# A change to a kernel

A Trainium2 kernel in raw Bass. Each change is traced through the code before it is run; then its result is given, and at the end why.

## The inputs

From the reference program:

~~~python
D_MODEL = 1024
BATCH = 1
SEQ = 512
DEPTH = 1
GRID_W = 64
NA_HEADS = 8
NA_HEAD_DIM = 64
NA_WIDTH = NA_HEADS * NA_HEAD_DIM
WIN_H_MAX = 8
WIN_W = 16
GLA_HEADS = 4
GLA_DK = 64
GLA_DV = 128
GLA_KEY_WIDTH = GLA_HEADS * GLA_DK
GLA_VAL_WIDTH = GLA_HEADS * GLA_DV
GLA_GATE_RANK = 16
GLA_GATE_NORMALIZER = 16.0
GLA_CHUNK = 64
MIX_WIDTH = NA_WIDTH + GLA_VAL_WIDTH
IN_SIZES = (NA_WIDTH, NA_WIDTH, NA_WIDTH, GLA_KEY_WIDTH, GLA_KEY_WIDTH, GLA_VAL_WIDTH, GLA_VAL_WIDTH, GLA_GATE_RANK, GLA_GATE_RANK)
IN_PROJ_WIDTH = sum(IN_SIZES)
N_GROUPS = 4
EXPERTS_PER_GROUP = 8
N_EXPERTS = N_GROUPS * EXPERTS_PER_GROUP
TOP_K_IN_GROUP = 2
D_FF_EXPERT = 512
RMS_EPS = 1e-6
kernel_name = 'hybrid_na_gla_hiermoe_encoder'
_drawn_inputs = setup_inputs
def setup_inputs(seed: int = 0) -> dict:
    key = jax.random.key(seed)
    ks = jax.random.split(key, 20)
    nrm = lambda k, shape, scale: jax.random.normal(k, shape, jnp.float32) * scale
    L = DEPTH
    return {
        'x': nrm(ks[0], (BATCH, SEQ, D_MODEL), 1.0),
        'norm_mix_g': 1.0 + nrm(ks[1], (L, D_MODEL), 0.01),
        'w_in': nrm(ks[2], (L, D_MODEL, IN_PROJ_WIDTH), D_MODEL ** -0.5),
        'w_g2_f': nrm(ks[3], (L, GLA_GATE_RANK, GLA_KEY_WIDTH), GLA_GATE_RANK ** -0.5),
        'b_g_f': nrm(ks[4], (L, GLA_KEY_WIDTH), 0.1),
        'w_g2_b': nrm(ks[5], (L, GLA_GATE_RANK, GLA_KEY_WIDTH), GLA_GATE_RANK ** -0.5),
        'b_g_b': nrm(ks[6], (L, GLA_KEY_WIDTH), 0.1),
        'gla_norm_g': 1.0 + nrm(ks[7], (L, GLA_DV), 0.01),
        'rpb': nrm(ks[8], (L, NA_HEADS, 2 * WIN_H_MAX - 1, 2 * WIN_W - 1), 0.02),
        'w_out': nrm(ks[9], (L, MIX_WIDTH, D_MODEL), MIX_WIDTH ** -0.5),
        'norm_ffn_g': 1.0 + nrm(ks[10], (L, D_MODEL), 0.01),
        'w_grp': nrm(ks[11], (L, D_MODEL, N_GROUPS), D_MODEL ** -0.5),
        'b_grp': nrm(ks[12], (L, N_GROUPS), 0.01),
        'w_exp': nrm(ks[13], (L, D_MODEL, N_EXPERTS), D_MODEL ** -0.5),
        'b_exp': nrm(ks[14], (L, N_EXPERTS), 0.01),
        'w_gate': nrm(ks[15], (L, N_EXPERTS, D_MODEL, D_FF_EXPERT), D_MODEL ** -0.5),
        'w_up': nrm(ks[16], (L, N_EXPERTS, D_MODEL, D_FF_EXPERT), D_MODEL ** -0.5),
        'w_down': nrm(ks[17], (L, N_EXPERTS, D_FF_EXPERT, D_MODEL), D_FF_EXPERT ** -0.5),
        'final_norm_g': 1.0 + nrm(ks[18], (D_MODEL,), 0.01),
    }
def setup_inputs(seed=0):
    import zlib
    import numpy as np
    out = dict(_drawn_inputs(seed))
    spreads = {}
    factors = {'norm_mix_g': 2.865,
     'b_g_f': 2.755,
     'gla_norm_g': 6.659,
     'rpb': 8.0,
     'norm_ffn_g': 3.817,
     'b_grp': 5.223,
     'b_exp': 5.499,
     'final_norm_g': 5.814}
    for name, (base, spread) in spreads.items():
        noise = np.random.default_rng([zlib.crc32(name.encode()), seed]).standard_normal(out[name].shape)
        drawn = base * np.exp(spread * noise) if base else spread * noise
        out[name] = __import__('jax').numpy.asarray(drawn.astype(out[name].dtype))
    for name, factor in factors.items():
        out[name] = (out[name] * factor).astype(out[name].dtype)
    return out
~~~

## The kernel

This version passes the check below. Parts that the changes do not touch are left out, as marked.

~~~python
from contextlib import ExitStack
import concourse.bass as bass
from concourse import mybir
ALU = mybir.AluOpType
ACT = mybir.ActivationFunctionType
AX = mybir.AxisListType
F32 = mybir.dt.float32
BF16 = mybir.dt.bfloat16
U32 = mybir.dt.uint32
I32 = mybir.dt.int32
P = 128
D = 1024
T = 512
TT = T // P
KC = D // P
# ... lines 16 to 21 left out
BLOCKS = GRID_W // BLK_W
# ... lines 23 to 34 left out
GROUPS, PER_GROUP = 4, 8
EXPERTS = GROUPS * PER_GROUP
FF = 512
FC = FF // P
SLOTS = 64
# ... lines 40 to 42 left out
LAST = EXPERTS - 1
PAIRED = EXPERTS // 2
SINGLY = 2
# ... lines 46 to 51 left out
LG = 8 + EXPERTS
UNIT_BANKS = 2
GV_UNITS = range(1, 5)
X_PIECES = [(0, 1), (1, 2), (2, 4), (4, 8)]
W_PIECES = [(4, 6), (6, 8)]
EARLY_K = 4
WARM_UP = 9
LR_TURN = 3
GLA_BANK = [0] * 6 + [2, 3]
GATE_BANK, HIDDEN_BANK, ROW_BANK = 0, 4, [3, 7]
MIXED = 1
Y_BANK = [7, 1]
SHARE_BANK = [1, 2, 6, 3, 7, 5, 0, 4]
IN_NQ, IN_NK, IN_NV, IN_GQK, IN_GV, IN_GR, IN_LR = 0, 512, 1024, 1536, 2048, 2560, 3072
def unit_bank(n):
    return 2 + n - GV_UNITS[0] if n in GV_UNITS else n % UNIT_BANKS
def landed(e, each, of_3):
    return sum(of_3 if n == 3 else each(n) for n in range(e % SETS, e + 1, SETS))
def first_half_landed(e):
    return landed(e, lambda n: 0 if n in JOINED else 16, 64)
def second_half_landed(e):
    return landed(e, lambda n: 16, 32)
def down_landed(e):
    return landed(e, lambda n: 0 if n in WHOLE else 48 if n == 2 else 16, 16)
def down_bank(e):
    return HIDDEN_BANK if e == LAST else 5
# ... lines 78 to 84 stand in the diff
    return int(kib * 256)
def mixer_and_moe(nc, x, x_T, rpb, w_in, w_g2, b_g, gla_g, g_mix, w_out, g_ffn_T, w_r, b_r, w_all, g_fin,
                  c_small, c_mask, c_scan, c_tok, out, limit=SLOTS):
    with ExitStack() as ctx:
        arena = ctx.enter_context(nc.sbuf_tensor("arena", [P, words(219)], F32))
        pbank = [ctx.enter_context(nc.psum_tensor(f"bank{i}", [P, 512], F32)) for i in range(8)]
        upper_b = ctx.enter_context(nc.sbuf_tensor("upper_b", [P, P], BF16))
        ones_b = ctx.enter_context(nc.sbuf_tensor("ones_b", [P, P], BF16))
        both_b = ctx.enter_context(nc.sbuf_tensor("both_b", [P, TT, EXPERTS], BF16))
        y_tok = nc.dram_tensor("y_tok", [2 * T * 2, D // 2], F32).ap()
        def sem(name):
            return ctx.enter_context(nc.semaphore(name))
# ... lines 97 to 138 left out
        x1 = at(144, TT, D)
# ... lines 140 to 145 left out
        h2_part = [[at(179 + 6 * t + 2 * i, D // 2).bitcast(BF16).rearrange("p (k q) -> p k q", k=KC) for i in range(3)]
# ... lines 147 to 161 left out
        ident, upper, causal, iota, iota1 = take(128), take(128), take(64), take(SLOTS), take(SLOTS)
        gmix, bg = take(8), take(4)
        b_r_sb = take(LG)
        gffn = take(KC)
        ssq, root, rstd = take(TT), take(TT), take(TT)
        dec = take(4 * NCH).rearrange("p (m n) -> p m n", m=4)
        oss, oroot, orstd = (take(16).rearrange("p (t h) -> p t h", t=TT) for _ in range(3))
        nmax, psum_, rsum = (take(32).rearrange("p (u h) -> p u h", h=2) for _ in range(3))
# ... lines 170 to 188 left out
        lg, lg_in = rtake(TT, LG), rtake(TT, EXPERTS)
# ... lines 190 to 194 left out
        hot = [at(217 + 0.5 * k, TT * EXPERTS // 2).bitcast(BF16).rearrange("p (t e) -> p t e", t=TT) for k in range(2)]
        rank = rtake(TT, 2)
        prod = at(214, TT, EXPERTS)
        code = at(216.5, TT, EXPERTS)
        xT = at(203, KC, 2 * SLOTS)
        hidT = at(207, 2, 2, SLOTS)
        hid = [at(208 + i, 256) for i in range(RING)]
        y_sb = [at(210 + 2 * i, 512) for i in range(RING)]
        pick = at(214, TT * SLOTS).bitcast(BF16).rearrange("p (t s) -> p t s", t=TT)
        pick_0 = at(215, TT * SLOTS // 2).bitcast(BF16).rearrange("p (t s) -> p t s", t=TT)
# ... lines 205 to 219 left out
        row_lo, row_hi = tok_c[:, 0:TT].unsqueeze(2), tok_c[:, TT:2 * TT].unsqueeze(2)
        row_odd, half_col = tok_c[:, 2 * TT:2 * TT + 1], tok_c[:, 2 * TT + 1:]
        later = extra[:, 80:84].unsqueeze(2)
        sooner = extra[:, 84:88].unsqueeze(2)
        page = extra[:, 88:96].rearrange("p (t k) -> p t k", k=2)
        by_slot = [at(207 + 0.5 * k, TT * SLOTS // 2).bitcast(BF16).rearrange("p (t s) -> p t s", t=TT) for k in range(2)]
        by_expert = [at(208 + 1.25 * k, TT * 5 * EXPERTS // 2).bitcast(BF16).rearrange("p (t a e) -> p t a e", t=TT, a=5)
                     for k in range(2)]
        rstd_slot = extra[:, 112:112 + EXPERTS]
# ... lines 229 to 237 left out
        g_cw = at(138, TT, EXPERTS)
# ... lines 239 to 247 left out
        sumsq_done, ms_done, root_done, rstd_done = sem("sumsq_done"), sem("ms_done"), sem("root_done"), sem("rstd_done")
# ... lines 249 to 267 left out
        wo_done, x1_done = sem("wo_done"), sem("x1_done")
        x2g_done, res_act = sem("x2g_done"), sem("res_act")
        lg_evicted, gu_half_done = sem("lg_evicted"), sem("gu_half_done")
        hi_done, rest_done, mid_done, parts_done = sem("hi_done"), sem("rest_done"), sem("mid_done"), sem("parts_done")
        h2T_done, h2T_act, h2T_vec, lg_done = sem("h2T_done"), sem("h2T_act"), sem("h2T_vec"), sem("lg_done")
# ... lines 273 to 280 left out
        xt_done, xt_evicted, gu_done, sil_done = sem("xt_done"), sem("xt_evicted"), sem("gu_done"), sem("sil_done")
# ... lines 282 to 302 left out
        def x1_by_chunk(t):
            return x1[:, t].rearrange("p (k q) -> p k q", k=KC)
        halves = [slice(0, KC // 2), slice(KC // 2, KC)]
# ... lines 306 to 310 left out
        def _(sp):
# ... lines 312 to 317 left out
            for t in range(TT):
                sp.dma_start(x1[:, t], x_d[t]).then_inc(x_in_sb[t], 16)
# ... lines 320 to 331 left out
            sp.dma_start(gla_gb, gla_g.broadcast_to((P, DV))).then_inc(late_in, 16)
            sp.dma_start(b_r_sb, b_r.broadcast_to((P, LG))).then_inc(late_in, 16)
            sp.dma_start(tok_c, c_tok).then_inc(late_in, 16)
            for g in range(3, 7):
                sp.wait_ge(unit_done, 1 + 4 * (g - 2))
                sp.dma_start(w_buf[groups[g][1]], win_d[:, :, groups[g][2]:groups[g][2] + 512]).then_inc(win_in[g], 16)
                if g == 4:
                    sp.wait_ge(st_zero, 1)
                    zeros = st[:, 0:D // P].rearrange("p a b -> p (a b)").unsqueeze(1).broadcast_to((P, TT, D))
# ... lines 341 to 348 left out
            sp.dma_start(gffn, g_ffn_T).then_inc(g2_in, 16)
# ... lines 350 to 375 left out
            load_half(1, 1)
            load_d(1)
            load_half(2, 0)
            def quarter_of_3(q):
                return slice(q * half_row // 2, (q + 1) * half_row // 2)
            sp.dma_start(flat_half(3, 1)[:, quarter_of_3(1)], half_d(3, 1)[:, quarter_of_3(1)]).then_inc(w2nd_in[3], 16)
# ... lines 382 to 388 stand in the diff
            load_over_residual(0)
            load_over_residual(1)
            sp.wait_ge(wo_done, 2 * TT)
            load_half(2, 1)
            sp.dma_start(flat_half(3, 1)[:, quarter_of_3(0)], half_d(3, 1)[:, quarter_of_3(0)]).then_inc(w2nd_in[3], 16)
            load_over_residual(2)
            load_over_residual(3)
            sp.wait_ge(lg_done, TT)
# ... lines 397 to 424 left out
            sp.wait_ge(d_done, EXPERTS - 2)
            sp.dma_start(gfb, g_fin.broadcast_to((P, D))).then_inc(gf_in, 16)
# ... lines 427 to 433 left out
            with sp.If(general > limit):
                sp.wait_ge(d_done, EXPERTS)
                with sp.Fori(0, EXPERTS) as e:
# ... lines 437 to 452 left out
        def _(pe):
# ... lines 454 to 494 left out
            for _ in range(WARM_UP):
# ... lines 496 to 522 left out
            for m in range(4):
                if m >= 2:
                    pe.wait_ge(k_rows_done, m - 1)
                for t in range(TT):
                    mm = pe.transpose(pbank[6 + m % 2][:, t * P:(t + 1) * P], k_dec[:, m, t * P:(t + 1) * P], ident)
# ... lines 528 to 596 left out
            def na_scores(i):
                pair, b = divmod(i, BLOCKS)
                if i >= 2:
                    pe.wait_ge(s_added, 2 * (i - 1))
                for par in range(2):
                    rows = slice(64 * par, 64 * par + 64)
                    k0 = KEY_START[b] * ROWS
                    mm = pe.matmul(pbank[2 + 2 * (i % 2) + par][:, 0:NKEY], na_q[rows, pair, b * P:(b + 1) * P],
                                   na_k[rows, pair, k0:k0 + NKEY], start=True, stop=True)
# ... lines 606 to 614 left out
            for h in range(GLA_HEADS):
                if h >= 2:
                    pe.wait_ge(yg_evicted, h - 1)
                for t in range(TT):
                    mm = pe.transpose(pbank[6 + h % 2][:, t * P:(t + 1) * P], o_rows[:, t, h * DV:(h + 1) * DV], ident)
# ... lines 620 to 641 left out
            for i in range(2, NU + 4):
# ... lines 643 to 646 left out
                if 0 <= i - 2 < NU:
# ... lines 648 to 651 left out
                    for par in range(2):
                        for c in range(2):
                            a = 2 * par + c
                            mm = pe.transpose(pbank[6][:, a * P:(a + 1) * P],
                                              probs[u % 4][:, par, c * P:(c + 1) * P], ident)
                    mm.then_inc(pT_done, 1)
                if 0 <= i - 3 < NU:
                    u = i - 3
                    pair, b = divmod(u, BLOCKS)
# ... lines 661 to 663 left out
                    if b == 0 and pair >= 2:
                        pe.wait_ge(yn_evicted, pair - 1)
                    v0 = KEY_START[b] * ROWS // 64
                    for c in range(2):
                        for par in range(2):
                            h = 2 * pair + par
                            mm = pe.matmul(pbank[Y_BANK[pair % 2]][64 * par:64 * par + 64, b * P:(b + 1) * P],
                                           na_v[:, v0 + 2 * c, h * NA_DIM:(h + 1) * NA_DIM], probsT[u % 2][:, 2 * par + c],
                                           start=(c == 0), stop=(c == 1))
# ... lines 673 to 685 stand in the diff
                    pe.wait_ge(h2T_act, t)
                    pe.wait_ge(h2T_vec, t)
# ... lines 688 to 709 stand in the diff
                for half in range(2):
                    out_proj(t, half)
            x1_T(0)
            out_proj(2, 0)
            pe.wait_ge(router_ready, 3)
            router(0)
            x1_T(1)
            out_proj(2, 1)
# ... lines 718 to 724 stand in the diff
                pe.wait_ge(both_done, min(t1, TT))
                for t in range(t0, t1):
                    for s in range(min(t + 1, TT)):
                        mm = pe.matmul(rank_bank(t)[:, t * EXPERTS:(t + 1) * EXPERTS], (upper_b if s == t else ones_b)[:],
                                       both_b[:, s], start=(s == 0), stop=(s == min(t, TT - 1)))
                mm.then_inc(rank_mm_done, 1)
# ... lines 731 to 742 stand in the diff
                for t in range(t0, t1):
                    for k in range(KC // 2):
                        for i in range(3):
                            mm = pe.matmul(pbank[ROW_BANK[half]][:, k * P:k * P + n], h2_part[t][i][:, KC // 2 * half + k],
                                           pick[:, t, 0:n], start=(t == 0 and k == 0 and i == 0),
                                           stop=(t == TT - 1 and k == KC // 2 - 1 and i == 2))
                if t1 == TT:
                    mm.then_inc(xt_done, 1)
            def rows_of_one(e, t0, t1):
                pe.wait_ge(picked, (e + 1) // 2)
                cols = slice((e - 1) % 2 * SLOTS, (e - 1) % 2 * SLOTS + SLOTS)
                for t in range(t0, t1):
                    for k in range(KC):
                        for i in range(3):
                            mm = pe.matmul(pbank[ROW_BANK[e % 2]][:, k * SLOTS:(k + 1) * SLOTS], h2_part[t][i][:, k],
                                           pick[:, t, cols], start=(t == 0 and k == 0 and i == 0),
                                           stop=(t == TT - 1 and k == KC - 1 and i == 2))
                if t1 == TT:
                    mm.then_inc(xt_done, 1)
            def last_hot_T():
                pe.wait_ge(picked, PAIRED + 1)
                for t in range(TT):
                    mm = pe.transpose(pbank[ROW_BANK[1]][:, t * P:(t + 1) * P], last_hot[:, t], ident)
                mm.then_inc(xt_done, 1)
            def residual_rows(t, half):
                for i in range(3):
                    pe.matmul(pbank[SHARE_BANK[2 * t + half]][:], ident_b,
                              h2_part[t][i][:, halves[half]].rearrange("p k q -> p (k q)"), start=(i == 0), stop=False)
            def gate_up(e):
                if LAST - 3 <= e < LAST:
                    residual_rows((e - LAST + 3) // 2, (e - LAST + 3) % 2)
                pe.wait_ge(xt_evicted, rows_ready(e, 0))
                if e in JOINED:
                    pe.wait_ge(w2nd_in[e % SETS], second_half_landed(e))
                elif e < LAST:
# ... lines 778 to 784 stand in the diff
                    if e == LAST and k == 2:
                        pe.wait_ge(xt_evicted, rows_ready(e, 1))
                        residual_rows(1, 1)
                    if e == LAST and k == 4:
                        last_hot_T()
                    if e == LAST and k == 6:
# ... lines 791 to 794 left out
                    for half in range(2):
                        cols = slice(half * 256, (half + 1) * 256)
                        both = pbank[GATE_BANK][64 * half:64 * half + 64, :].rearrange("p (g f) -> p g f", g=2)
                        mm = pe.matmul(both, xT[:, k, rows], gate_and_up(e, k)[:, :, cols], start=(k == 0), stop=(k == KC - 1))
# ... lines 799 to 801 left out
            def hidden_T(e):
                pe.wait_ge(hid_done, e + 1)
                pe.nop(nofuse=True)
                for cc in range(2):
                    mm = pe.transpose(pbank[4][:, cc * P:(cc + 1) * P], hid[e % RING][:, cc:256:2], ident)
# ... lines 807 to 819 left out
            def destinations():
                pe.wait_ge(rows_split, 1)
                for k in range(2):
                    for t in range(TT):
                        for half in range(2):
                            mm = pe.matmul(pbank[6][64 * half:64 * half + 64, 0:5 * EXPERTS], by_slot[k][:, t],
                                           by_expert[k][:, t].rearrange("p a e -> p (a e)"),
                                           start=(k == 0 and t == 0), stop=(k == 1 and t == TT - 1))
# ... lines 828 to 845 stand in the diff
                pe.wait_ge(pages_in[t], 32)
                for half in range(2):
                    mm = pe.matmul(pbank[SHARE_BANK[2 * t + half]][:], later_diag[:, t], got[1][:, t, half * 512:(half + 1) * 512],
                                   start=False, stop=complete)
                    if complete:
                        mm.then_inc(share_done, 1)
# ... lines 852 to 858 left out
            for e in range(EXPERTS):
# ... lines 860 to 862 left out
                pair, half = (e + 1) // 2, (e + 1) % 2
                if e == 2 * SINGLY:
                    pick_rows(pair, 0, 0, TT)
                if e < 2 * SINGLY:
                    rows_of_one(e + 1, 0, TT - 1)
                elif e < LAST:
                    pick_rows(pair, half, 0, TT - 1)
# ... lines 870 to 875 left out
                if e < 2 * SINGLY:
                    rows_of_one(e + 1, TT - 1, TT)
                elif e < LAST:
                    pick_rows(pair, half, TT - 1, TT)
                down(e)
            later_rows(0, False)
            pe.wait_ge(y_evicted, EXPERTS)
# ... lines 883 to 891 left out
            with pe.If(general > limit):
                for t in range(TT):
                    for g in range(2):
                        if 2 * t + g >= 1:
                            pe.wait_ge(a_copied, 2 * t + g)
                        for k in range(4):
                            for i in range(3):
                                mm = pe.matmul(pbank[0][:, k * P:(k + 1) * P], h2_part[t][i][:, 4 * g + k], ident_b,
# ... lines 900 to 902 left out
                with pe.Fori(0, EXPERTS) as e:
                    pe.wait_ge(a_w, 48 * e + 48)
                    for t in range(TT):
# ... lines 906 to 913 left out
                        for k in range(FC):
                            mm = pe.transpose(pbank[3][:, k * P:(k + 1) * P], g_hid[:, ff_chunk(k)], ident)
# ... lines 916 to 924 left out
        def _(act):
            def scaled_copy(dst, src, scale):
                return nc.scalar.activation(dst, src, ACT.Identity, scale=scale)
            for t in range(TT):
                act.wait_ge(x_in_sb[t], 16)
                nc.scalar.activation(junk[:, t], x1[:, t], ACT.Square, accum_out=ssq[:, t:t + 1]).then_inc(sumsq_done, 1)
# ... lines 931 to 946 left out
            act.wait_ge(rstd_done, TT)
# ... lines 948 to 1022 left out
            for i in range(2, NU + 4):
# ... lines 1024 to 1031 left out
                if i >= 4 and (i - 4) % BLOCKS == BLOCKS - 1:
                    pair = (i - 4) // BLOCKS
                    act.wait_ge(pv_done, i - 3)
                    nc.scalar.copy(yT[:, pair].rearrange("p (r w) -> p w r", w=GRID_W),
                                   pbank[Y_BANK[pair % 2]][:].rearrange("p (w r) -> p w r", r=ROWS)).then_inc(yn_evicted, 1)
            def square(t, half):
                act.wait_ge(x1_done, 2 * t + half + 1)
                act.wait_ge(sumsq_done, TT + 2 * t + half)
                nc.scalar.activation(junk2, x1[:, t, half * 512:(half + 1) * 512], ACT.Square, scale=D ** -0.5,
                                     accum_out=ssq2[:, t, half:half + 1]).then_inc(sumsq_done, 1)
            def square_root(t):
                act.wait_ge(ms_done, TT + t + 1)
                nc.scalar.activation(root2[:, t:t + 1], ssq2[:, t, 0:1], ACT.Sqrt).then_inc(root_done, 1)
            def x1_T_evict(t):
                act.wait_ge(h2T_done, t + 1)
                if t >= 2:
                    act.wait_ge(lg_done, t - 1)
                nc.scalar.copy(hT2[t % 2][:, 0:4].rearrange("p a b -> p (a b)"), pbank[4][:]).then_inc(h2T_act, 1)
            def hi(t, half):
                act.wait_ge(x1_done, 2 * t + half + 1)
                nc.scalar.copy(h2_part[t][0][:, halves[half]], x1_by_chunk(t)[:, halves[half]]).then_inc(hi_done, 1)
            def mid(t, half):
                act.wait_ge(rest_done, 2 * t + half + 1)
                nc.scalar.copy(h2_part[t][1][:, halves[half]], rest2[t % 2][:, halves[half]]).then_inc(mid_done, 1)
# ... lines 1056 to 1061 left out
            square_root(0)
# ... lines 1063 to 1066 left out
            x1_T_evict(0)
            square(1, 1)
            mid(1, 1)
            square_root(1)
            hi(2, 0)
            square(2, 0)
            mid(2, 0)
            x1_T_evict(1)
            hi(2, 1)
            square(2, 1)
            mid(2, 1)
            square_root(2)
            x1_T_evict(2)
# ... lines 1080 to 1090 stand in the diff
            nc.scalar.activation(eexp, ediff, ACT.Exp).then_inc(cexp_done, 1)
            nc.scalar.activation(oroot[:, 0, 0:1], oss[:, 0, 0:1], ACT.Silu)
            def silu(e):
                act.wait_ge(gu_done, e + 1)
                if e == 0:
                    act.wait_ge(rows_joined, 1)
                nc.scalar.activation(hid[e % RING], pbank[GATE_BANK][:, 0:256], ACT.Silu,
                                     scale=rstd_slot[:, e:e + 1]).then_inc(sil_done, 1)
            def hidden_T_evict(e):
                act.wait_ge(ht_done, e + 1)
# ... lines 1101 to 1107 stand in the diff
            act.wait_ge(most_done, 1)
            general = act.value_load(most[0:1, 0:1], min_val=0, max_val=T)
            with act.If(general > limit):
                for c in range(2 * TT):
                    act.wait_ge(a_T, c + 1)
                    for j in range(4):
                        k = 4 * (c % 2) + j
                        m = scaled_copy(g_hT[c // 2][:, k], pbank[0][:, j * P:(j + 1) * P], gffn[:, k:k + 1])
                    m.then_inc(a_copied, 1)
                with act.Fori(0, EXPERTS) as e:
# ... lines 1118 to 1124 left out
            for t in range(TT):
# ... lines 1126 to 1129 left out
                if t >= 1:
                    act.wait_ge(rstd_done, 2 * TT + t)
# ... lines 1132 to 1134 left out
        def _(dve):
            def tt(out_, a, b, op):
                return nc.vector.tensor_tensor(out_, a, b, op)
# ... lines 1138 to 1144 left out
            for t in range(TT):
# ... lines 1146 to 1148 left out
                nc.vector.reciprocal(rstd[:, t:t + 1], root[:, t:t + 1]).then_inc(rstd_done, 1)
                dve.wait_ge(rstd_done, t + 1)
                nc.vector.tensor_scalar(rstd_diag[:, t], ident, rstd[:, t:t + 1], None, ALU.mult).then_inc(diag_done, 1)
# ... lines 1152 to 1169 left out
            def spread(v, d, i):
                return v[:, d * half:(d + 1) * half, i:i + 1].broadcast_to((P, half, CHUNK))
# ... lines 1172 to 1177 left out
            def same_dirs(v):
                return v.rearrange("p m t -> p (m t)").unsqueeze(1).broadcast_to((P, 2, HP * T))
# ... lines 1180 to 1188 left out
            for t in range(TT):
# ... lines 1190 to 1196 left out
                gain = gla_gb.unsqueeze(1).broadcast_to((P, GLA_HEADS, DV))
# ... lines 1198 to 1200 left out
            for par in range(2):
                for c in range(2):
                    cm = causal[64 * c:64 * c + 64].bitcast(U32).unsqueeze(1).broadcast_to((64, 8, CHUNK))
# ... lines 1204 to 1242 left out
            nc.vector.tensor_copy(upper_b[:], upper).then_inc(router_ready, 1)
            nc.vector.memset(ones_b[:], 1.0).then_inc(router_ready, 1)
            dve.wait_ge(g2_in, 32)
            tt(wr_sb, wr_sb, gffn.unsqueeze(2).broadcast_to((P, KC, LG)), ALU.mult).then_inc(router_ready, 1)
            dve.wait_ge(bias_done, 3 * NA_HEADS)
            def scale_probs(u):
# ... lines 1249 to 1251 left out
                tt(probs[u % 4], probs[u % 4], rsum[:, u].unsqueeze(2).broadcast_to((P, 2, NKEY)), ALU.mult).then_inc(p_scaled, 1)
            for i in range(NU + 5):
# ... lines 1254 to 1258 left out
                if i % 2 == 0 and i >= 6:
                    j = i // 2 - 3
                    dve.wait_ge(og_done, j + 1)
                    xv = x1[:, j // 2, (j % 2) * 512:(j % 2 + 1) * 512]
                    tt(xv, xv, pbank[GLA_BANK[j]][:], ALU.add).then_inc(og_added, 1)
                if i < NU:
                    pair, b = divmod(i, BLOCKS)
# ... lines 1266 to 1268 left out
                    for par in range(2):
                        tt(probs[i % 4][:, par], pbank[2 + 2 * (i % 2) + par][:, 0:NKEY], bias[:, 2 * pair + par, BIAS_VAR[b]],
# ... lines 1271 to 1273 left out
                if 1 <= i <= NU and i != 2:
                    scale_probs(i - 1)
            n_step = [0]
            def then(ins):
                n_step[0] += 1
                ins.then_inc(route_step, 1)
                dve.wait_ge(route_step, n_step[0])
            def route_groups(t0, t1):
                dve.wait_ge(lg_done, t1)
                for t in range(t0, t1):
                    nc.vector.scalar_tensor_tensor(lg[:, t], pbank[6 + t % 2][:, 0:LG], rstd2[:, t:t + 1], b_r_sb, ALU.mult,
                                                   ALU.add).then_inc(lg_evicted, 1)
                dve.wait_ge(lg_evicted, t1)
                for t in range(t0, t1):
                    m = nc.vector.max(gtop[:, t], lg[:, t, 0:8])
                then(m)
                for t in range(t0, t1):
                    m = nc.vector.max_index(itop8[:, t], gtop[:, t], lg[:, t, 0:8])
                then(m)
            def route_experts(t0, t1):
                n = t1 - t0
                ts = slice(t0, t1)
                then(tt(gout[:, ts], iota[:, 0:GROUPS].unsqueeze(1).broadcast_to((P, n, GROUPS)),
                        itop8[:, ts, 0:1].broadcast_to((P, n, GROUPS)), ALU.not_equal))
                for t in range(t0, t1):
                    m = nc.vector.scalar_tensor_tensor(lg_in[:, t].rearrange("p (g e) -> p g e", g=GROUPS),
                                                       gout[:, t].unsqueeze(2).broadcast_to((P, GROUPS, PER_GROUP)), LOWEST,
                                                       lg[:, t, 8:].rearrange("p (g e) -> p g e", g=GROUPS), ALU.mult, ALU.add)
                then(m)
                for t in range(t0, t1):
                    m = nc.vector.max(etop[:, t], lg_in[:, t])
                then(m)
                for t in range(t0, t1):
                    m = nc.vector.max_index(eidx[:, t], etop[:, t], lg_in[:, t])
                then(m)
                for k in range(2):
                    m = tt(hot[k][:, ts], iota[:, 0:EXPERTS].unsqueeze(1).broadcast_to((P, n, EXPERTS)),
                           eidx[:, ts, k:k + 1].broadcast_to((P, n, EXPERTS)), ALU.is_equal)
                then(m)
                tt(both_b[:, ts], hot[0][:, ts], hot[1][:, ts], ALU.add).then_inc(both_done, n)
            def first_slots(t0, t1):
                n = t1 - t0
                ts = slice(t0, t1)
                dve.wait_ge(rank_mm_done, max(t1 - 1, 1))
                incl = pbank[2 if t1 < TT else 1][:, 0:TT * EXPERTS].rearrange("p (t e) -> p t e", e=EXPERTS)
                then(tt(code[:, ts], incl[:, ts], both_b[:, ts], ALU.mult))
                tt(pick_0[:, ts], iota1.unsqueeze(1).broadcast_to((P, n, SLOTS)), code[:, ts, 0:1].broadcast_to((P, n, SLOTS)),
                   ALU.is_equal).then_inc(first_picked, 1)
            def split_rstd():
                tt(gexp, lg[:, :, 0:GROUPS], gtop[:, :, 0:1].broadcast_to((P, TT, GROUPS)), ALU.subtract).then_inc(cdiff_done, 1)
                tt(ediff, etop[:, :, 1:2], etop[:, :, 0:1], ALU.subtract).then_inc(cdiff_done, 1)
                then(nc.vector.tensor_copy(rstd_part[0], rstd2))
                then(tt(rstd_rest[0], rstd2, rstd_part[0], ALU.subtract))
                then(nc.vector.tensor_copy(rstd_part[1], rstd_rest[0]))
                then(tt(rstd_rest[1], rstd_rest[0], rstd_part[1], ALU.subtract))
                then(nc.vector.tensor_copy(rstd_part[2], rstd_rest[1]))
                then(nc.vector.tensor_copy(eid, eidx[:, :, 0:2]))
            dve.wait_ge(og_added, 2 * TT)
            def residual(t, half):
                dve.wait_ge(wo_done, 2 * t + half + 1)
                xv = x1[:, t, half * 512:(half + 1) * 512]
                tt(xv, xv, pbank[2 * (t % 2) + half][:], ALU.add).then_inc(x1_done, 1)
            def mean_square(t):
                dve.wait_ge(sumsq_done, TT + 2 * (t + 1))
                nc.vector.scalar_tensor_tensor(ssq2[:, t, 0:1], ssq2[:, t, 0:1], EPS, ssq2[:, t, 1:2], ALU.add,
                                               ALU.add).then_inc(ms_done, 1)
            def inverse_root(t):
# ... lines 1341 to 1347 stand in the diff
            def rest(t, half):
                dve.wait_ge(hi_done, 2 * t + half + 1)
                if t >= 2:
                    dve.wait_ge(parts_done, 2 * (t - 2) + half + 1)
                tt(rest2[t % 2][:, halves[half]], x1_by_chunk(t)[:, halves[half]], h2_part[t][0][:, halves[half]],
                   ALU.subtract).then_inc(rest_done, 1)
# ... lines 1354 to 1362 left out
            x1_T_evict(0)
# ... lines 1364 to 1368 left out
            x1_T_evict(1)
            residual(2, 1)
            rest(2, 1)
            route_groups(0, 2)
            mean_square(2)
            route_experts(0, 2)
            residual(3, 0)
# ... lines 1376 to 1394 stand in the diff
                    m = nc.vector.tensor_tensor(pick[:, :, i * SLOTS:(i + 1) * SLOTS],
                                                iota1.unsqueeze(1).broadcast_to((P, TT, SLOTS)),
                                                code[:, :, e:e + 1].broadcast_to((P, TT, SLOTS)), ALU.is_equal)
                m.then_inc(picked, 1)
            def slots_and_weights():
                for k in range(2):
                    then(tt(prod, hot[k], code, ALU.mult))
                    then(nc.vector.tensor_reduce(rank[:, :, k:k + 1], prod, AX.X, ALU.add))
                for k in range(2):
                    tt(by_slot[k], iota1.unsqueeze(1).broadcast_to((P, TT, SLOTS)),
                       rank[:, :, k:k + 1].broadcast_to((P, TT, SLOTS)), ALU.is_equal)
                    for i in range(3):
                        tt(by_expert[k][:, :, 2 + i], hot[k], rstd_part[i].unsqueeze(2).broadcast_to((P, TT, EXPERTS)), ALU.mult)
# ... lines 1408 to 1412 left out
                for k in range(2):
                    m = tt(by_expert[k][:, :, 0], hot[k], page[:, :, k:k + 1].broadcast_to((P, TT, EXPERTS)), ALU.mult)
                m.then_inc(rows_split, 1)
                dve.wait_ge(rank_mm_done, 4)
                nc.vector.tensor_reduce(most, pbank[1][:, TT * EXPERTS:(TT + 1) * EXPERTS], AX.X, ALU.max).then_inc(most_done, 1)
            def weights():
                dve.wait_ge(cexp_done, 1)
                then(nc.vector.tensor_reduce(gsum, gexp, AX.X, ALU.add))
                dve.wait_ge(cexp_done, 2)
                then(nc.vector.tensor_scalar(eden, eexp, 1.0, None, ALU.add))
                then(tt(eden, eden, gsum, ALU.mult))
                then(nc.vector.reciprocal(comb[:, :, 0:1], eden))
                then(tt(comb[:, :, 1:2], comb[:, :, 0:1], eexp, ALU.mult))
                tt(part, comb, later.broadcast_to((P, TT, 2)), ALU.mult)
# ... lines 1427 to 1448 stand in the diff
                dve.wait_ge(sil_done, e + 1)
                nc.vector.scalar_tensor_tensor(hid[e % RING], pbank[GATE_BANK][:, 256:512], rstd_slot[:, e:e + 1], hid[e % RING],
                                               ALU.mult, ALU.mult).then_inc(hid_done, 1)
            def y_evict(e):
                dve.wait_ge(d_done, e + 1)
                if e >= RING:
                    dve.wait_ge(y_stored[e % RING], 16 * (e // RING))
                nc.vector.tensor_copy(y_sb[e % RING], pbank[down_bank(e)][:]).then_inc(y_evicted, 1)
            def last_one_hots():
                slots_twice = iota1.unsqueeze(1).broadcast_to((P, 2, SLOTS))
                for t in range(TT):
                    w = comb_by[:, t, 1:2]
                    nc.vector.tensor_scalar(later_diag[:, t], ident, w, None, ALU.mult)
                    m = nc.vector.scalar_tensor_tensor(last_hot[:, t].rearrange("p (h s) -> p h s", h=2), slots_twice,
# ... lines 1463 to 1469 stand in the diff
            def join_destinations():
                dve.wait_ge(rows_summed, 1)
                nc.vector.tensor_reduce(rstd_slot, pbank[6][:, 2 * EXPERTS:5 * EXPERTS].rearrange("p (i e) -> p e i", i=3), AX.X,
                                        ALU.add).then_inc(rows_joined, 1)
                nc.vector.scalar_tensor_tensor(tab_f, pbank[6][:, 0:EXPERTS], 256.0, half_col.broadcast_to((P, EXPERTS)),
                                               ALU.mult, ALU.add).then_inc(rows_joined, 1)
                dve.wait_ge(rows_joined, 2)
                tt(tab_f, tab_f, pbank[6][:, EXPERTS:2 * EXPERTS], ALU.add).then_inc(rows_joined, 1)
# ... lines 1478 to 1480 left out
            for e in range(EXPERTS):
# ... lines 1482 to 1484 left out
                if e < 2 * SINGLY:
# ... lines 1486 to 1496 left out
            def final_root(t):
                dve.wait_ge(root_done, 2 * TT + t + 1)
                nc.vector.reciprocal(rstd3[:, t:t + 1], root3[:, t:t + 1]).then_inc(rstd_done, 1)
            def last_tile():
# ... lines 1501 to 1503 left out
                dve.wait_ge(rstd_done, 3 * TT)
# ... lines 1505 to 1511 left out
            with dve.If(general > limit):
                dve.wait_ge(d_done, EXPERTS)
                for t in range(TT):
                    x2_by_chunk = x2[:, t].rearrange("p (k q) -> p k q", k=KC)
                    nc.vector.tensor_scalar(g_cw[:, t], hot[0][:, t], comb[:, t, 0:1], None, ALU.mult).then_inc(a_cw, 1)
                    tt(x2_by_chunk, h2_part[t][0], h2_part[t][1], ALU.add).then_inc(a_cw, 1)
# ... lines 1518 to 1520 left out
                    tt(x2_by_chunk, x2_by_chunk, h2_part[t][2], ALU.add).then_inc(a_cw, 1)
                dve.wait_ge(a_cw, 4 * TT)
                nc.vector.tensor_copy(x2[:, 0, 0:1], x2[:, 0, 0:1]).then_inc(a_acc, 1)
                with dve.Fori(0, EXPERTS) as e:
# ... lines 1525 to 1537 left out
                dve.wait_ge(a_acc, 2 * TT * EXPERTS + 1)
# ... lines 1539 to 1574 left out
        def _(pool):
# ... lines 1576 to 1591 left out
            keys = gk.rearrange("p m t -> p (m t)").unsqueeze(1).broadcast_to((P, 2, HP * T))
# ... lines 1593 to 1603 left out
            for t in range(TT):
                for half in range(2):
                    pool.wait_ge(mid_done, 2 * t + half + 1)
                    nc.gpsimd.tensor_tensor(h2_part[t][2][:, halves[half]], rest2[t % 2][:, halves[half]],
                                            h2_part[t][1][:, halves[half]], ALU.subtract).then_inc(parts_done, 1)
            last_row = EXPERTS * SLOTS - 1
# ... lines 1610 to 1618 left out
def constants():
# ... lines 1620 to 1625 left out
    c[:, 320:384] = np.arange(SLOTS)
    c[:, 384:448] = np.arange(1, SLOTS + 1)
# ... lines 1628 to 1639 left out
    tok[:, 2 * TT + 1] = 4 * T + (np.arange(P) >= SLOTS)
    return c, mask.reshape(P, -1), scan, tok
def chunk_rows(w):
    return w.reshape(EXPERTS, KC, P, FF).transpose(0, 2, 1, 3)
def down_rows(w):
    return w.reshape(EXPERTS, 2, P, 2, D).transpose(0, 2, 1, 3, 4).reshape(EXPERTS, P, FC * D)
def kernel(**inputs):
# ... lines 1647 to 1655 left out
    ins = {
# ... lines 1657 to 1669 left out
        "w_all": np.concatenate([np.stack([chunk_rows(a["w_gate"][0]), chunk_rows(a["w_up"][0])], axis=3).reshape(EXPERTS, P, -1),
# ... lines 1671 to 1682 left out
~~~

## The check

Each version is built for the chip and then run in the instruction-level simulator with its race detector on. The run must end, and the outputs must be finite and agree with the reference within bounds. A version can fail by a data race, a semaphore race, a deadlock, NaN or inf, wrong values, a read of memory that it has not written, or a refusal by the build. The simulator fills memory that was never written with NaN and refuses most reads of bytes that still belong to an earlier tile.

## Change 1, to the kernel above

~~~diff
--- before.py
+++ after.py
@@ -78,7 +78,11 @@
 def experts_of(pair):
     return range(2 * pair + 1, min(2 * pair + 3, EXPERTS))
 def rows_ready(e, half):
-    return e + 1 if e <= 2 * SINGLY else 2 * ((e - 1) // 2) + half + 2
+    if e == 0:
+        return half + 1
+    return e + 2 if e <= 2 * SINGLY else 2 * ((e - 1) // 2) + half + 3
+def transposed(t):
+    return t + 1 if t < TT - 1 else TT + 1
 def ff_chunk(k):
     return slice(256 * (k // 2) + k % 2, 256 * (k // 2) + 256, 2)
 def words(kib):
@@ -382,7 +386,7 @@
             sp.dma_start(down_unit(2)[:, 2], down_d(2)[:, 2 * D:3 * D]).then_inc(wd_in[2], 16)
             def load_over_residual(t):
                 cols = slice(t * D, (t + 1) * D)
-                sp.wait_ge(h2T_done, t + 1)
+                sp.wait_ge(h2T_done, transposed(t))
                 sp.wait_ge(parts_done, 2 * (t + 1))
                 sp.wait_ge(sumsq_done, TT + 2 * (t + 1))
                 sp.dma_start(flat_half(3, 0)[:, cols], half_d(3, 0)[:, cols]).then_inc(w1st_in[3], 16)
@@ -673,13 +677,14 @@
                     mm.then_inc(pv_done, 1)
                 if i >= NU + 2:
                     gla_share(i - 4)
-            def out_proj(t, half):
+            def out_proj(t, half, ks=range(KC // 2)):
                 if t >= 2:
                     pe.wait_ge(x1_done, 2 * (t - 2) + half + 1)
-                for k in range(KC // 2):
+                for k in ks:
                     mm = pe.matmul(pbank[2 * (t % 2) + half][:], yT[:, k, t * P:(t + 1) * P],
                                    w_on[:, k, half * 512:(half + 1) * 512], start=(k == 0), stop=(k == KC // 2 - 1))
-                mm.then_inc(wo_done, 1)
+                if ks[-1] == KC // 2 - 1:
+                    mm.then_inc(wo_done, 1)
             def x1_T(t):
                 pe.wait_ge(x1_done, 2 * (t + 1))
                 if t >= 1:
@@ -688,22 +693,26 @@
                 for k in range(KC):
                     mm = pe.transpose(pbank[4 + k // 4][:, (k % 4) * P:(k % 4 + 1) * P], x1[:, t, k * P:(k + 1) * P], ident)
                 mm.then_inc(h2T_done, 1)
-            def router(t, ks=range(KC)):
+            def last_x1_T(half):
+                t = TT - 1
+                pe.wait_ge(x1_done, 2 * t + half + 1)
+                pe.wait_ge(h2T_vec if half else h2T_act, t)
+                for k in range(KC // 2 * half, KC // 2 * (half + 1)):
+                    mm = pe.transpose(pbank[4 + half][:, (k % 4) * P:(k % 4 + 1) * P], x1[:, t, k * P:(k + 1) * P], ident)
+                mm.then_inc(h2T_done, 1)
+            def router(t):
                 pe.wait_ge(h2T_act, t + 1)
-                pe.wait_ge(h2T_vec, t + 1)
                 if t >= 2:
                     pe.wait_ge(lg_evicted, t - 1)
-                for k in ks:
+                for k in range(KC):
+                    if k == KC // 2:
+                        pe.wait_ge(h2T_vec, t + 1)
                     mm = pe.matmul(pbank[6 + t % 2][:, 0:LG], hT2[t % 2][:, k], wr_sb[:, k],
                                    start=(k == 0), stop=(k == KC - 1))
-                if ks[-1] == KC - 1:
-                    mm.then_inc(lg_done, 1)
+                mm.then_inc(lg_done, 1)
             pe.wait_ge(yn_evicted, PAIRS)
             pe.wait_ge(wout_in, 16)
             pe.wait_ge(og_added, 6)
-            def keep_clock(n):
-                for _ in range(n):
-                    pe.matmul(pbank[0][:, 0:P], ident, ident, start=True, stop=True)
             for t in range(2):
                 if t == 1:
                     pe.wait_ge(og_added, 2 * TT)
@@ -718,7 +727,8 @@
             router(1)
             out_proj(3, 0)
             x1_T(2)
-            out_proj(3, 1)
+            out_proj(3, 1, range(0, 1))
+            router(2)
             def rank_bank(t):
                 return pbank[2] if t < TT - 1 else pbank[1]
             def ranks(t0, t1):
@@ -731,12 +741,14 @@
             def first_rows(t):
                 pe.wait_ge(first_picked, max(t, 1))
                 pe.wait_ge(parts_done, 2 * (t + 1))
-                for k in range(KC):
-                    for i in range(3):
-                        mm = pe.matmul(pbank[3][:, k * SLOTS:(k + 1) * SLOTS], h2_part[t][i][:, k], pick_0[:, t],
-                                       start=(t == 0 and k == 0 and i == 0), stop=(t == TT - 1 and k == KC - 1 and i == 2))
-                if t == TT - 1:
-                    mm.then_inc(xt_done, 1)
+                for half in range(2):
+                    for k in range(KC // 2):
+                        for i in range(3):
+                            mm = pe.matmul(pbank[3 + half][:, k * SLOTS:(k + 1) * SLOTS], h2_part[t][i][:, KC // 2 * half + k],
+                                           pick_0[:, t], start=(t == 0 and k == 0 and i == 0),
+                                           stop=(t == TT - 1 and k == KC // 2 - 1 and i == 2))
+                    if t == TT - 1:
+                        mm.then_inc(xt_done, 1)
             def pick_rows(pair, half, t0, t1):
                 n = SLOTS * len(experts_of(pair))
                 pe.wait_ge(picked, pair + 1)
@@ -778,7 +790,7 @@
                     pe.wait_ge(w1st_in[e % SETS], first_half_landed(e))
                 rows = slice(0, SLOTS) if e % 2 else slice(SLOTS, 2 * SLOTS)
                 for k in range(KC):
-                    if k == KC // 2 and e > 2 * SINGLY:
+                    if k == KC // 2 and (e == 0 or e > 2 * SINGLY):
                         pe.wait_ge(xt_evicted, rows_ready(e, 1))
                     if k == KC // 2 and e < LAST and e not in JOINED:
                         pe.wait_ge(w2nd_in[e % SETS], second_half_landed(e))
@@ -828,18 +840,15 @@
                 mm.then_inc(rows_summed, 1)
             pe.wait_ge(x1_done, 2 * TT - 1)
             ranks(0, 2)
-            router(2, range(0, KC // 2))
-            x1_T(3)
-            router(2, range(KC // 2, KC))
-            keep_clock(2)
+            out_proj(3, 1, range(1, KC // 2))
+            last_x1_T(0)
+            last_x1_T(1)
+            ranks(2, 3)
             router(3)
             first_rows(0)
-            ranks(2, 3)
             first_rows(1)
-            keep_clock(5)
             ranks(3, 4)
             first_rows(2)
-            keep_clock(2)
             first_rows(3)
             ranks(TT, TT + 1)
             def later_rows(t, complete):
@@ -1080,11 +1089,11 @@
             hi(3, 0)
             square(3, 0)
             mid(3, 0)
+            x1_T_evict(3)
             hi(3, 1)
             square(3, 1)
+            square_root(3)
             mid(3, 1)
-            x1_T_evict(3)
-            square_root(3)
             act.wait_ge(cdiff_done, 1)
             nc.scalar.activation(gexp, gexp, ACT.Exp).then_inc(cexp_done, 1)
             act.wait_ge(cdiff_done, 2)
@@ -1101,7 +1110,7 @@
                 nc.scalar.copy(hidT.rearrange("p c h t -> p (c h t)"), pbank[4][:, 0:256]).then_inc(ht_evicted, 1)
             for e in range(EXPERTS):
                 if e == LAST:
-                    act.wait_ge(xt_done, 2 * PAIRED + 2)
+                    act.wait_ge(xt_done, 2 * PAIRED + 3)
                     nc.scalar.copy(last_pick.rearrange("p t q -> p (t q)"), pbank[ROW_BANK[1]][:]).then_inc(last_picked, 1)
                 silu(e)
                 hidden_T_evict(e)
@@ -1341,7 +1350,7 @@
                 dve.wait_ge(root_done, TT + t + 1)
                 nc.vector.reciprocal(rstd2[:, t:t + 1], root2[:, t:t + 1]).then_inc(rstd_done, 1)
             def x1_T_evict(t):
-                dve.wait_ge(h2T_done, t + 1)
+                dve.wait_ge(h2T_done, transposed(t))
                 if t >= 2:
                     dve.wait_ge(lg_done, t - 1)
                 nc.vector.tensor_copy(hT2[t % 2][:, 4:8].rearrange("p a b -> p (a b)"), pbank[5][:]).then_inc(h2T_vec, 1)
@@ -1376,19 +1385,18 @@
             x1_T_evict(2)
             rest(3, 0)
             inverse_root(2)
+            route_groups(2, 3)
+            route_experts(2, 3)
             residual(3, 1)
             first_slots(0, 2)
+            x1_T_evict(3)
             rest(3, 1)
-            x1_T_evict(3)
             mean_square(3)
-            route_groups(2, 3)
+            first_slots(2, 3)
             inverse_root(3)
-            route_experts(2, 3)
             route_groups(3, 4)
             route_experts(3, 4)
-            first_slots(2, 3)
             first_slots(3, 4)
-            split_rstd()
             def pick_slots(pair):
                 es = experts_of(pair)
                 for i, e in enumerate(es):
@@ -1427,22 +1435,23 @@
                 then(tt(comb_by, comb, sooner.broadcast_to((P, TT, 2)), ALU.mult))
                 tt(comb_by[:, :, 0:1], comb_by[:, :, 0:1], part[:, :, 1:2], ALU.add)
                 then(tt(comb_by[:, :, 1:2], comb_by[:, :, 1:2], part[:, :, 0:1], ALU.add))
-            def first_rows_T_evict():
-                dve.wait_ge(xt_done, 1)
-                tt(xT[:, :, SLOTS:2 * SLOTS], pbank[3][:].rearrange("p (k t) -> p k t", k=KC),
-                   gffn.unsqueeze(2).broadcast_to((P, KC, SLOTS)), ALU.mult).then_inc(xt_evicted, 1)
+            def first_rows_T_evict(half):
+                ks = halves[half]
+                dve.wait_ge(xt_done, half + 1)
+                tt(xT[:, ks, SLOTS:2 * SLOTS], pbank[3 + half][:, 0:KC // 2 * SLOTS].rearrange("p (k t) -> p k t", k=KC // 2),
+                   gffn[:, ks].unsqueeze(2).broadcast_to((P, KC // 2, SLOTS)), ALU.mult).then_inc(xt_evicted, 1)
             def rows_T_evict(pair, half):
                 n = SLOTS * len(experts_of(pair))
                 ks = halves[half]
                 dve.wait_ge(gu_done, 2 * pair + 1)
-                dve.wait_ge(xt_done, 2 * pair + half + 2)
+                dve.wait_ge(xt_done, 2 * pair + half + 3)
                 tt(xT[:, ks, 0:n], pbank[ROW_BANK[half]][:].rearrange("p (k t) -> p k t", k=KC // 2)[:, :, 0:n],
                    gffn[:, ks].unsqueeze(2).broadcast_to((P, KC // 2, n)), ALU.mult).then_inc(xt_evicted, 1)
             def rows_of_one_evict(e):
                 slots = slice((e - 1) % 2 * SLOTS, (e - 1) % 2 * SLOTS + SLOTS)
                 if e > 1:
                     dve.wait_ge(gu_done, e - 1)
-                dve.wait_ge(xt_done, e + 1)
+                dve.wait_ge(xt_done, e + 2)
                 tt(xT[:, :, slots], pbank[ROW_BANK[e % 2]][:].rearrange("p (k t) -> p k t", k=KC),
                    gffn.unsqueeze(2).broadcast_to((P, KC, SLOTS)), ALU.mult).then_inc(xt_evicted, 1)
             def hidden(e):
@@ -1463,7 +1472,9 @@
                                                        code[:, t, LAST:], w.unsqueeze(1).broadcast_to((P, 2, SLOTS)),
                                                        ALU.is_equal, ALU.mult)
                 m.then_inc(picked, 1)
-            first_rows_T_evict()
+            first_rows_T_evict(0)
+            first_rows_T_evict(1)
+            split_rstd()
             slots_and_weights()
             nc.vector.tensor_copy(ident_b, ident)
             pick_slots(0)
~~~

### Trace

1. The hunks, in order.
 - `rows_ready` is shifted by one for the extra `xt_done`/`xt_evicted` increment, and `transposed(t)` is new.
 - SP's `load_over_residual` waits `h2T_done` at `transposed(t)`.
 - PE `out_proj` takes `ks`, so bank 3 of (3,1) can be split.
 - PE adds `last_x1_T(half)` on banks 4 and 5. `router` loses `ks` and takes its `h2T_vec` wait at k=4. `keep_clock` goes.
 - PE runs `out_proj(3, 1, range(0, 1))` and then `router(2)` early.
 - `first_rows` is split over banks 3 and 4, with two `xt_done` increments.
 - `gate_up(0)` waits `xt_evicted` twice.
 - PE's tail is reordered: `ranks(2, 3)` now precedes `router(3)` and `first_rows(0)`.
 - ACT's `x1_T_evict(3)` and `square_root(3)` move earlier, and the last `xt_done` constant rises by one.
 - DVE's `x1_T_evict` uses `transposed`.
 - DVE's routing calls are reordered and `split_rstd` moves later.
 - The first-row evictions are split in two, and the `xt_done` thresholds rise by one.

2. Counts of `xt_done`. `first_rows(3)` gives 1 and 2, and `rows_of_one` for experts 1 to 4 gives 3 to 6. `rows_of_one_evict(e)` waits e+2, which is 3 for e=1 and 6 for e=4. Pair 2 halves give 7 and 8, and `2 * pair + half + 3` gives 7 and 8. The last pair is 14 (experts 29 and 30), giving 31 and 32. `PAIRED` is 16, so `last_hot_T` makes 33 or a higher count only through pair 15; `2 * PAIRED + 3` is 35.

3. Correction to the pair numbering in step 2: `experts_of(15)` is range(31, 32), so pair 15 exists with halves 33 and 34. `last_hot_T` is then 35, which agrees. `rows_ready(0, 0)` is 1, `rows_ready(0, 1)` is 2, `rows_ready(4, ·)` is 6 and `rows_ready(5, 0)` is 2·2+3 = 7. All of these fit.

4. Counts of `h2T_done`. `x1_T(0..2)` gives 3, `last_x1_T(0)` gives 4 and `last_x1_T(1)` gives 5. ACT copies bank 4 at 4. DVE copies bank 5 at `transposed(3)` = 5, and SP overwrites x1 rows of tile 3 only at 5. Those close.

5. Split of `out_proj(3, 1)`. k=0 opens bank 3 after `x1_done` 4, then `router(2)` writes bank 6 and `ranks(0, 2)` writes bank 2, so no `start=True` lands in bank 3 before k=1..3. `wo_done` rises only at k=3, which is 8, and `residual(3, 1)` waits 8. The group stays intact.

6. Banks 3 and 4 in `first_rows`. Could they overwrite unread data? `last_x1_T(1)` waits `x1_done` 8, so `residual(3, 1)` has read bank 3. `router(3)` waits `h2T_act` 4, so ACT has read bank 4. Each half stays inside its bank: 4 chunks of 64 are 256 fp32. The later `hidden_T(0)` write of bank 4 follows `gate_up(0)`, whose k=4 wait is `xt_evicted` 2. Closed.

7. Deadlock. DVE's `route_groups(2, 3)` needs `lg_done` 3 from `router(2)`. That needs `h2T_vec` 3 (already issued on DVE), `h2T_act` 3 and `lg_evicted` 1. DVE then reaches `residual(3, 1)`, which needs `wo_done` 8. PE gets there after `ranks(0, 2)`, which needs only `both_done` 2. `first_slots(0, 2)` needs `rank_mm_done` 1, already passed by PE. `x1_T_evict(3)` needs 5, which PE supplies after `x1_done` 8. `first_slots(2, 3)` needs `rank_mm_done` 2 from `ranks(2, 3)`, which needs `both_done` 3 from `route_experts(2, 3)`. No cycle appears in the printed lines.

8. Who orders `ranks(2, 3)` against DVE's reads of bank 2? `first_slots(0, 2)` reads `incl = pbank[2 if t1 < TT else 1]`, which is bank 2 at columns 0:64, after `rank_mm_done` 1. `ranks(2, 3)` writes `rank_bank(2)`, also bank 2, at columns 64:96 and on the same partitions. Before the change PE ran `first_rows(0)` first, whose `pe.wait_ge(first_picked, max(t, 1))` made that read finish. Now PE's waits before `ranks(2, 3)` are `x1_done` 8, `h2T_vec` 3 and `both_done` 3. On DVE the sources of all three precede `first_slots(0, 2)`: `route_experts(2, 3)`, then `residual(3, 1)`, then `first_slots(0, 2)`. Nothing makes the PE write wait for that DVE read. The Trainium skill's PSUM page says a TensorE write and a VectorE read of one bank and quadrant at once is a collision, even on disjoint columns. This suspicion stands.

9. DVE neighbours of `inverse_root`. Its only write is `nc.vector.reciprocal(rstd2[:, t:t + 1], ...)` with `then_inc(rstd_done, 1)`. The next call is now `route_groups(2, 3)`. That waits only `lg_done` 3 and then reads `rstd2[:, t:t + 1]` as a per-partition scalar. `router(2)` never depends on `rstd_done`, so `lg_done` 3 does not cover the reciprocal. Formerly `first_slots(0, 2)`, with its `then` wait, stood between.

10. The same holds for t=3. `inverse_root(3)` is followed at once by `route_groups(3, 4)`, waiting `lg_done` 4, where `route_experts(2, 3)` and its `then` waits used to intervene. The Trainium skill's VectorE page says a `[P,1]` statistic used as the next op's scalar operand is read stale without a semaphore. Elsewhere the kernel guards this pattern: `reciprocal(rstd[:, t:t + 1], ...)` is followed by `dve.wait_ge(rstd_done, t + 1)`.

11. Remaining places. `split_rstd` still precedes `slots_and_weights`, and ACT's `cdiff_done` waits precede `silu`, which DVE needs only later. `hT2[1]` is rewritten for t=3 after `lg_done` 2. These close. The lines around `rest(3, 1)` bring no new access.

12. Weighing. Counts and progress are sound, so the run should not stop on a wait. Two orderings were lost: `rstd2` from the reciprocal to the very next scalar operand (t=2 and t=3), and bank 2 between `ranks(2, 3)` and `first_slots(0, 2)`. The first is unordered on every schedule and is met first, at `route_groups(2, 3)`. The second is a bank conflict of the same class. Stale values could also give wrong numbers, but the detector should report the unordered access before any comparison. The forecast is a data race.

Verdict before the run: it fails with a data race (chance of passing: 4 in 100).

### Result

The version failed with a data race.

~~~text
RaceCondition: Single-core race (core 0)
READ(arena) without proper synchronization with prior op WRITE(arena) which is DVE instruction #237, but this READ is only synchronized with DVE instructions through #235.
Prior Instruction I-5599 : DVE Reciprocal wait:S[root_done]>=7 out=[dt.float32@arena_set+45766:[[56064, 128], [1, 1]]] in=[dt.float32@arena_set+45762:[[56064, 128], [1, 1]]]  update:S[rstd_done]++1
Current Instruction I-5601 : DVE TensorScalarPtr wait:S[lg_done]>=3 out=[dt.float32@arena_set+54096:[[56064, 128], [1, 40]]] in=[dt.float32@bank6_set:[[512, 128], [1, 40]], dt.float32@arena_set+45766:[[56064, 128], [1, 1]], dt.float32@arena_set+45516:[[56064, 128], [1, 40]]] op0=AluOpType.mult reverse0=False op1=AluOpType.add reverse1=False apply_transpose=False is_tensor_scalar_addr=False is_scalar_tensor_tensor=True is_tensor_tensor_scan=False negate_second_output=False  update:S[lg_evicted]++1
~~~

## Trying a fix

Step 9: I-5599 (`root_done>=7`, DVE #237) is `inverse_root(2)`'s reciprocal; I-5601 (`lg_done>=3`, covered through #235) reads its scalar. `route_groups` must wait `rstd_done` at `TT + t1`, which also closes step 10. Step 8's bank 2 conflict needs `first_picked` 1 before `ranks(2, 3)`.

~~~diff
--- before.py
+++ after.py
@@ -844,4 +844,5 @@
             last_x1_T(0)
             last_x1_T(1)
+            pe.wait_ge(first_picked, 1)
             ranks(2, 3)
             router(3)
@@ -1290,4 +1291,5 @@
             def route_groups(t0, t1):
                 dve.wait_ge(lg_done, t1)
+                dve.wait_ge(rstd_done, TT + t1)
                 for t in range(t0, t1):
                     nc.vector.scalar_tensor_tensor(lg[:, t], pbank[6 + t % 2][:, 0:LG], rstd2[:, t:t + 1], b_r_sb, ALU.mult,
~~~

The first `TT` counts of `rstd_done` come from `rstd`, so `TT + t1` is exactly the reciprocal of the last tile read. `first_picked` 1 follows the bank 2 read and needs only `rank_mm_done` 1, already issued, so no cycle arises. The risk is that the reciprocals of tiles 0 and 1 are likely, not visibly, before `route_groups(0, 2)`, or that a left-out line hides another lost ordering. A pass is expected. Chance of passing: 86 in 100.

The patched version passed the check.

The pass confirms that the first race is gone and that both waits are met; the patched version was not run on a chip. It also bears out the "likely" placement of `inverse_root(0)` and `inverse_root(1)`, which rests on left-out lines. The `rstd_done` wait cures the fault. The `first_picked` wait was not tested alone; it gives up any overlap of `ranks(2, 3)` with `first_slots(0, 2)`, the `pick_0` write included.

## Why change 1 failed

The rule, from the Trainium skill's VectorE page, is that queue order on one engine does not make a read after a write safe; a semaphore wait that covers the write does. In the passing kernel the `then(...)` waits of `first_slots(0, 2)` and `route_experts(2, 3)` covered the two reciprocals by waiting on later DVE instructions.

A chip may be harmed: the page measured a `[P,1]` statistic from `tensor_reduce`, read as the next op's scalar with no semaphore between, stale in every trial. Here the producer is a reciprocal, and the `lg_done` wait may delay the read until the write has landed.

The trace in hindsight. The forecast was right, by the cause the message names: step 9 decided it, and step 10 named the same gap at t = 3, which the failing run did not reach. False step: 2, "The last pair is 14 (experts 29 and 30)". The last pair is 15 (expert 31), with counts 33 and 34, so `last_hot_T` makes 35; step 3 corrected this.

Step 8's second fault, `ranks(2, 3)` writing bank 2 with no wait on the `first_slots(0, 2)` read, holds in the code. Its list of PE's waits leaves out the wait of `last_x1_T(0)` for `h2T_act` 3, which ACT's `x1_T_evict(2)` raises without needing that read. No run shows the fault: the failing run stopped earlier, and the patched version already waits there. Step 7's freedom from deadlock is supported by the patched version, which keeps the order of calls, adds two waits and ran to the end.

To carry over. When calls on one VectorE queue are reordered, check each result that a later op of that queue reads, such as a `[P,1]` scalar, for a semaphore wait that covers its write; an intervening call's waits may have been the only protection. Do the same for PE writes to a PSUM bank whose reader was ordered by a call that moved.
